# Two stacks of two transformer layers, the second with adaptive modulation

A Trainium2 kernel in raw Bass, and a series of changes to it. Each change is traced through the code, then its result is given.

Weights stream through the four-slot buffer `raw`; ScalarE and VectorE split them into `whi` and `wlo`, and PE forms each product from three matmuls into one of four rotating PSUM banks. `s_low` tells PE that a unit is split, `s_used` that its matmuls are done, and `s_free` that its bank has been read. Beside the feed-forward stages GpSimd loads 144 modulation tiles into a ring, and VectorE's `ada` reduces each of them against both rows of `cs` and writes `mod` with the bias added. In the second stack `norm2` forms `scl` from `mod`, and `ffn2` forms `hgt`, the halved gates that `update` applies to `h`. Instructions on one engine that depend on each other are ordered by semaphores too, often through `chained`.

## The inputs

The reference program's inputs, by name, type and shape:

~~~text
x: float32 [1, 256, 1024]
w_in: float32 [2, 1024, 6912]
attn_sinks: float32 [2, 8]
conv_w: float32 [2, 3, 512]
w_branch_a: float32 [2, 512, 1024]
w_branch_b: float32 [2, 512, 1024]
w_branch_c: float32 [2, 512, 1024]
w_out: float32 [2, 1024, 1024]
ln1_g: float32 [2, 1024]
ln1_b: float32 [2, 1024]
w_ffn_gate: float32 [2, 1024, 2816]
w_ffn_up: float32 [2, 1024, 2816]
w_ffn_down: float32 [2, 2816, 1024]
ln2_g: float32 [2, 1024]
ln2_b: float32 [2, 1024]
c_2: float32 [1, 1024]
ctx_2: float32 [1, 256, 1024]
c_ctx_2: float32 [1024]
w_ada_2: float32 [2, 1024, 9216]
b_ada_2: float32 [2, 9216]
g_ffn1_2: float32 [2, 1024]
w1_ffn1_2: float32 [2, 1024, 2816]
w3_ffn1_2: float32 [2, 1024, 2816]
w2_ffn1_2: float32 [2, 2816, 1024]
g_mix_2: float32 [2, 1024]
w_in_2: float32 [2, 1024, 1952]
w_dw_2: float32 [2, 31, 384]
b_dw_2: float32 [2, 384]
ln_g_conv_2: float32 [2, 384]
ln_b_conv_2: float32 [2, 384]
w_pw_conv_2: float32 [2, 384, 1024]
b_pw_conv_2: float32 [2, 1024]
g_qnorm_2: float32 [2, 384]
w_uq_2: float32 [2, 384, 768]
g_kvnorm_2: float32 [2, 256]
w_ukv_2: float32 [2, 256, 1024]
w_o_mla_2: float32 [2, 512, 1024]
w_fourier_2: float32 [2, 512, 1024]
b_fourier_2: float32 [2, 1024]
w_bgate_2: float32 [2, 1024, 3072]
b_bgate_2: float32 [2, 3072]
w_out_2: float32 [2, 1024, 1024]
g_ffn2_2: float32 [2, 1024]
w1_ffn2_2: float32 [2, 1024, 2816]
w3_ffn2_2: float32 [2, 1024, 2816]
w2_ffn2_2: float32 [2, 2816, 1024]
g_final_2: float32 [1024]
~~~

## The kernel

This version passes the check below. Parts that the changes do not touch are left out, as marked.

~~~python
from contextlib import ExitStack
import numpy as np
import concourse.bass as bass
from concourse import mybir
ALU = mybir.AluOpType
ACT = mybir.ActivationFunctionType
F32 = mybir.dt.float32
F32R = mybir.dt.float32r
AX_X = mybir.AxisListType.X
P = 128
L = 2
D = 1024
DT = D // P
S = 256
QT = S // P
HD = 64
H = 8
FF = 2816
FT = FF // P
CHUNKS = [8, 8, FT - 16]
ALPHA = (2 * L) ** 0.25
LN_EPS = 1e-5
EPS = 1e-6
SLOTS = 4
SLOT = 8 * P
NADA = 9
CT = 3
TAPS = 31
PAD = TAPS // 2
ROPE = 32
QK = HD + ROPE
QLT, KVT = 3, 2
FG = 4
SLOPES = [2.0 ** (-8.0 * (i + 1.0) / (2 * H)) for i in range(2 * H)]
ADA_TILES = L * NADA * DT
BESIDE = {"up00": 2, "up01": 1, "up02": 1, "up10": 1, "up11": 1, "up12": 1, "fup100": 4, "fup101": 4, "fup102": 4,
# ... lines 37 to 59 left out
class Plan:
    def __init__(self):
        self.start, self.count, self.kt, self.offset = {}, {}, [], []
        at = 0
        for name, units in stages():
            self.start[name], self.count[name] = len(self.kt), len(units)
            for kt in units:
                self.kt.append(kt)
                self.offset.append(at)
                at += P * kt * P
        self.units = len(self.kt)
        self.ada, at, loads = {}, 0, [0] * 4
        self.ada_end = []
        for name, n in BESIDE.items():
            iters = self.count[name] // SLOTS
            self.ada[name] = (at, n, tuple(loads), len(self.ada_end))
            self.ada_end += [at + n * (i + 1) for i in range(iters)]
            at += n * iters
            for s in range(n):
                loads[s] += iters
        assert at == ADA_TILES
    def ada_iterations(self, tiles):
        return sum(e < tiles for e in self.ada_end) + 1
    def freed(self, u):
        return u // SLOTS
class Tally:
    def __init__(self, eng, sem):
        self.eng, self.sem, self.n, self.per, self.it = eng, sem, 0, 0, 0
    def add(self, ins, k=1):
        ins.then_inc(self.sem, k)
        self.n += k
        return ins
    def wait(self, k=0):
        self.n += k
        self.eng.wait_ge(self.sem, self.n + self.per * self.it)
    def enter(self, it, per):
        self.it, self.per, self.at = it, per, self.n
    def leave(self, iters):
        assert self.n - self.at == self.per, (self.sem, self.n - self.at, self.per)
        self.n += self.per * (iters - 1)
        self.it = self.per = 0
def repeat(eng, iters, body, tallies):
    if iters <= 0:
        return
# ... lines 104 to 127 left out
DFT, NDFT = columns([("chan", 2 * P), ("tok", QT * 2 * S)])
def program(nc, xT, ctxT, w_stream, w_ada, c_d, par1_d, par2_d, cst0_d, cst1_d, cst2_d, dft_d, out):
    plan = Plan()
    U = plan.start
    T2 = 2 * S
    with ExitStack() as ctx:
        def sem(name):
            return ctx.enter_context(nc.semaphore(name))
        def sb(where, name, shape, dt=F32):
            return where.enter_context(nc.sbuf_tensor(name, shape, dt))
        raw = sb(ctx, "raw", [P, SLOTS, SLOT])
        whi = sb(ctx, "whi", [P, SLOTS, SLOT], F32R)
        wlo = sb(ctx, "wlo", [P, SLOTS, SLOT], F32R)
        cst0 = sb(ctx, "cst0", [P, NCST0])
        cst2 = sb(ctx, "cst2", [P, NCST2])
        par2 = sb(ctx, "par2", [P, NPAR2])
        mod = sb(ctx, "mod", [P, L, NADA * DT, 2])
        h = sb(ctx, "h", [P, DT, T2])
        cs = sb(ctx, "cs", [P, 2, D])
        sums = sb(ctx, "ada_sums", [P, 8])
        small = sb(ctx, "small", [P, 5, H * QT])
        ident, ones = cst0[:, 0:P], cst0[:, P:2 * P]
        ln_eps, rms_eps = cst0[:, 2 * P:2 * P + 1], cst0[:, 2 * P + 1:2 * P + 2]
        one = ExitStack()
        gates = sb(one, "gates", [P, 24, S])
        qa = sb(one, "qa", [P, 4, S])
        ka = sb(one, "ka", [P, S])
        va = sb(one, "va", [P, QT, P])
        qc = sb(one, "qc", [P, 4, S])
# ... lines 157 to 190 left out
        banks = [ctx.enter_context(nc.psum_tensor(f"bank{b}", [P, 512], F32)) for b in range(8)]
# ... lines 192 to 194 left out
        def p2(name, l, n):
            at, _ = PAR2[name]
            return par2[:, at + l * n:at + (l + 1) * n]
        def mods(l, n):
            return mod[:, l, n * DT:(n + 1) * DT, :]
        dist = {k: cst1[:, CST1[f"dist_{k}"][0]:CST1[f"dist_{k}"][0] + QT * S] for k in "ac"}
        cos, sin = cst2[HD:QK, 0:S], cst2[HD:QK, S:2 * S]
        turn = cst2[HD:QK, 2 * S:2 * S + ROPE]
        s_land = [sem(f"unit_landed{s}") for s in range(SLOTS)]
        s_high = sem("unit_high_ready")
        s_low = sem("unit_low_ready")
        s_used = sem("unit_used")
        s_free = [sem(f"bank_read{s}") for s in range(SLOTS)]
        s_ada_land = [sem(f"ada_landed{s}") for s in range(4)]
        s_ada_sum = sem("ada_sums_ready")
        s_ada_mod = sem("ada_modulation_ready")
        s_x = sem("x_landed")
        s_const = sem("constants_landed")
        s_c = sem("c_landed")
        s_dft = sem("dft_landed")
        s_out = sem("out_landed")
        s_dve = sem("dve_step")
        s_val = sem("dve_value_ready")
        s_dop = sem("dve_operand_ready")
        s_split = sem("act_split_ready")
# ... lines 220 to 239 left out
        def after(u):
            return s_free[u % SLOTS], plan.freed(u) + 1
# ... lines 242 to 245 left out
        def _(sp):
            used = Tally(sp, s_used)
            def load(u, it=0, per=0):
                if u >= SLOTS:
                    sp.wait_ge(s_low, u - SLOTS + 1 + per * it)
                n = plan.kt[u] * P
                if per:
                    src = w_stream[bass.ds((plan.offset[u + per] - plan.offset[u]) * it + plan.offset[u], P * n)]
                else:
                    src = w_stream[plan.offset[u]:plan.offset[u] + P * n]
                sp.dma_start(raw[:, u % SLOTS, 0:n], src.rearrange("(p n) -> p n", p=P)).then_inc(s_land[u % SLOTS], 16)
            def run(u0, n, per):
                iters = n // per
                if iters > 1:
                    with sp.Fori(0, iters - 1) as i:
                        for j in range(per):
                            load(u0 + j, i, per)
                for u in range(u0 + max(iters - 1, 0) * per, u0 + n):
                    load(u)
            sp.dma_start(x1[:, :, :], xT.rearrange("p (t s) -> p t s", t=DT)).then_inc(s_x, 16)
            for u in range(SLOTS):
                load(u)
            sp.dma_start(par1[:, :], par1_d).then_inc(s_const, 16)
            sp.dma_start(cst0[:, :], cst0_d).then_inc(s_const, 16)
            sp.dma_start(cst1[:, :], cst1_d).then_inc(s_const, 16)
            sp.dma_start(cst2[:, :], cst2_d).then_inc(s_const, 16)
            sp.dma_start(par2[:, :], par2_d).then_inc(s_const, 16)
            sp.dma_start(h[:, :, 0:S], ctxT.rearrange("p (t s) -> p t s", t=DT)).then_inc(s_const, 16)
            for name, n in plan.count.items():
                per = 12 if name.startswith("bm") else SLOTS
                first = SLOTS if U[name] == 0 else 0
                run(U[name] + first, n - first, per)
                if name.startswith("mix"):
                    sp.wait_ge(s_used, U[name] + 1)
                    sp.dma_start(dft[:, 0:NDFT], dft_d).then_inc(s_dft, 16)
            for m in range(DT):
                sp.wait_ge(s_outv, m + 1)
                sp.dma_start(out[:, m * S:(m + 1) * S], big1[:, m, S:T2]).then_inc(s_out, 16)
            sp.wait_ge(s_out, 16 * DT)
        @block.gpsimd
        def _(pool):
            free = {"up00": ("merge0", 23), "up10": ("merge1", 23), "fup100": ("down12", 7),
                    "fup200": ("bout0", 0), "fup110": ("fdown202", 7)}
            pool.dma_start(cs[:, :, :], c_d.rearrange("p (s d) -> p s d", s=2)).then_inc(s_c, 16)
            for name, (first, per, _, _) in plan.ada.items():
                if name in free:
                    stage, j = free[name]
                    pool.wait_ge(*after(U[stage] + j))
                if name == "fup100":
                    pool.wait_ge(s_mid, DT)
                def load(r, i):
                    n = P * D
                    at = (first + r) * n
                    src = w_ada[at:at + n] if i is None else w_ada[bass.ds(per * n * i + at, n)]
                    to = ring(name)[r]
                    pool.dma_start(to, src.rearrange("(p a b) -> p a b", p=P,
                                                     a=to.shape[1])).then_inc(s_ada_land[r], 16)
                if first:
                    pool.wait_ge(s_ada_sum, 2 * first)
                for r in range(per):
                    load(r, None)
                with pool.Fori(1, plan.count[name] // SLOTS) as i:
                    for r in range(per):
                        pool.wait_ge(s_ada_sum, 2 * per * i + 2 * (first + r + 1 - per))
                        load(r, i)
        @block.scalar
        def _(act):
# ... lines 313 to 322 left out
            def stream(u0, n, per, evac, tallies=()):
                iters = n // per
                def body(i):
                    for j in range(per):
                        high(u0 + j + 2, i, per)
                        evac(j, i)
                repeat(act, iters - 1, body, tallies)
                for j in range(per):
                    high(u0 + n - per + j + 2)
                    evac(j, iters - 1)
# ... lines 333 to 344 left out
            act.wait_ge(s_c, 16)
            sc.activation(cs[:, :, :], cs[:, :, :], ACT.Silu).then_inc(s_aval, 1)
            def attention1(kind, y0):
                val.wait(1)
                for n in range(H * QT):
                    sc.activation(lg[:, n, :], lg[:, n, :], ACT.Exp, bias=small[:, 1, n:n + 1],
                                  scale=HD ** -0.5, accum_out=small[:, 2, n:n + 1]).then_inc(s_aval, 1)
                if kind == "a":
                    sc.activation(small[:, 3, :], small[:, 4, :], ACT.Exp).then_inc(s_aval, 1)
                for n in range(H + 1):
                    if n < H:
                        turned.wait(1)
                        b = banks[6 + n % 2]
                        sc.copy(pt1[:, n % 2, 0:S], b[:, 0:S])
                        sc.copy(pt1[:, n % 2, S + P:2 * S], b[:, S + P:2 * S]).then_inc(s_pt, 1)
                    if n >= 1 and n % 2 == 0:
                        head.wait(1)
                        sc.copy(y1hi[:, y0 + n // 2 - 1, :], banks[n // 2 - 1][:, 0:S]).then_inc(s_ahi, 1)
            def hidden(stage, c, c0, c1, sg, hid, ht):
                u0 = U[f"{stage}{c}"]
                sc.preload_act_table(ACT.Silu)
                def evac(j, i):
                    k = j // 2
                    if j % 2 == 0:
                        done(u0, j, i, 4)
                        sc.activation(sg(k)[:, c0:c1], bank(u0, j)[:, c0:c1], ACT.Silu).then_inc(read(u0, j), 1)
                    else:
                        act.wait_ge(*after_at(u0, j, i, 4))
                        sc.copy(ht[:, 2 * i + k, c0:c1], hid(k)[:, c0:c1]).then_inc(s_ahi, 1)
                stream(u0, plan.count[f"{stage}{c}"], 4, evac)
            def norm1(g, b, last):
                for m in range(0, DT, 2):
                    val.wait(1)
                    sc.activation(lg[:, m:m + 2, :], x1[:, m:m + 2, :], ACT.Square).then_inc(s_sq, 1)
                stat.wait(1)
                sc.activation(rs1, banks[5][:, 0:S], ACT.Sqrt, bias=ln_eps, scale=1.0 / D).then_inc(s_aval, 1)
                for m in range(DT):
                    if m % 2 == 0:
                        val.wait(1)
                    gm, bm = g[:, m:m + 1], b[:, m:m + 1]
                    if last:
                        sc.activation(h[:, m, S:T2], lg[:, m, :], ACT.Identity, bias=bm, scale=gm).then_inc(s_mid, 1)
                    else:
                        sc.activation(x1hi[:, m, :], lg[:, m, :], ACT.Identity, bias=bm, scale=gm)
                        sc.activation(x1[:, m, :], lg[:, m, :], ACT.Identity, bias=bm, scale=gm).then_inc(s_ahi, 1)
# ... lines 390 to 427 left out
            act.wait_ge(s_mid, DT)
            def norm2(l, which, c0, ready):
                for m in range(DT):
                    if ready:
                        act.wait_ge(*after(ready + m))
                    sc.activation(big1[:, m, c0:T2], h[:, m, c0:T2], ACT.Square).then_inc(s_sq, 1)
                stat.wait(1)
                sc.activation(rs2[:, c0:T2], banks[4][:, c0:T2], ACT.Sqrt, bias=rms_eps,
                              scale=1.0 / D).then_inc(s_aval, 1)
                if which is None:
                    return
                for m in range(DT):
                    val.wait(1)
                    for s in range(c0 // S, 2):
                        bs = mods(l, 3 * which)[:, m, s:s + 1]
                        gs = scl[:, which, m, s:s + 1]
                        cols = slice(s * S, (s + 1) * S)
                        sc.activation(uhi[:, m, cols], big1[:, m, cols], ACT.Identity, bias=bs, scale=gs)
                        ins = sc.activation(big1[:, m, cols], big1[:, m, cols], ACT.Identity, bias=bs, scale=gs)
                    ins.then_inc(s_ahi, 1)
            def ffn2(l, f, c0):
                for c, n in enumerate(CHUNKS):
                    hidden(f"fup{f}{l}", c, c0, T2, lambda k: pp[:, k, :], lambda k: pp[:, 2 + k, :], yhi)
                    stream(U[f"fdown{f}{l}{c}"], 8, 4, lambda j, i: None)
            def low_norm(src, n, c0, dst, width):
                for m in range(n):
                    sc.activation(big1[:, 4 + m, c0:T2], src[:, m, c0:T2], ACT.Square).then_inc(s_sq, 1)
                stat.wait(1)
                sc.activation(rs2[:, c0:T2], banks[4][:, c0:T2], ACT.Sqrt, bias=rms_eps,
                              scale=1.0 / width).then_inc(s_aval, 1)
                for m in range(n):
                    val.wait(1)
                    sc.copy(yhi[:, dst[m], c0:T2], src[:, m, c0:T2]).then_inc(s_ahi, 1)
            def attention2(s):
                nk = (s + 1) * S
                N = H * QT
# ... lines 464 to 478 left out
            for l in range(L):
# ... lines 480 to 485 left out
                for j in range(16):
# ... lines 487 to 490 left out
                    if j >= 13:
                        sc.activation(acc[:, j - 13, cc:T2], src, ACT.Sigmoid).then_inc(read(u0, j), 1)
                    else:
                        to = (big2[:, j, cc:T2] if j < 4 else big1[:, j - 4, cc:T2] if j < 6 else
                              vt[:, 3, cc:T2] if j == 6 else vt[:, j - 7, cc:T2] if j < 10 else
                              big2[:, 4 + j - 10, cc:T2])
                        sc.copy(to, src).then_inc(read(u0, j), 1)
                N = FG * (2 - c0 // S)
                for n in range(N + 1):
# ... lines 500 to 537 left out
                sc.activation(rs2[:, c0:T2], banks[5][:, c0:T2], ACT.Sqrt, bias=rms_eps,
                              scale=1.0 / (CT * P)).then_inc(s_aval, 1)
                lng, lnb = p2("ln_g", l, CT), p2("ln_b", l, CT)
                for m in range(CT):
# ... lines 542 to 549 left out
                def evac_g2(j, i):
                    if j % 2 == 0:
                        br, m = j % 6 // 2, 2 * i + j // 6
                        done(u3, j, i, 12)
                        sc.activation(pp[:, br, c0:T2], bank(u3, j)[:, c0:T2], ACT.Sigmoid,
                                      bias=bg[:, bass.ds(br * DT + m, 1)]).then_inc(read(u3, j), 1)
                stream(u3, 6 * DT, 12, evac_g2)
                for m in range(DT):
# ... lines 558 to 564 left out
        def _(dve):
# ... lines 566 to 568 left out
            def low(u, it=0, per=0):
                if u >= plan.units:
                    return
                dve.wait_ge(s_high, u + 1 + per * it)
                n = plan.kt[u] * P
                ve.tensor_tensor(wlo[:, u % SLOTS, 0:n], raw[:, u % SLOTS, 0:n],
                                 whi[:, u % SLOTS, 0:n].bitcast(F32), ALU.subtract).then_inc(s_low, 1)
            def stream(u0, n, per, evac, tallies=()):
                iters = n // per
                def body(i):
                    for j in range(per):
                        low(u0 + j + 2, i, per)
                        evac(j, i)
                repeat(dve, iters - 1, body, tallies)
                for j in range(per):
                    low(u0 + n - per + j + 2)
                    evac(j, iters - 1)
            def done(u0, j, i, per):
                dve.wait_ge(s_used, u0 + j + per * i + 1)
            def bank(u0, j):
                return banks[(u0 + j) % SLOTS]
            def read(u0, j):
                return s_free[(u0 + j) % SLOTS]
            def rest(dst, src, hi):
                ve.tensor_tensor(dst, src, hi.bitcast(F32), ALU.subtract).then_inc(s_split, 1)
            def chained(ins):
                step.add(ins)
                step.wait()
            nothing = lambda j, i: None
            low(0)
            low(1)
            for m in range(DT):
                ahi.wait(1)
                rest(x1lo[:, m, :], x1[:, m, :], x1hi[:, m, :])
            aval.wait(1)
            def ada(name, j, i):
                first, per, loads, before = plan.ada[name]
                for o in range(2 * per):
                    if o * 4 // (2 * per) != j:
                        continue
                    r, s = o // 2, o % 2
                    if s == 0:
                        dve.wait_ge(s_ada_land[r], 16 * i + 16 * (loads[r] + 1))
                    if o == 0 and not (isinstance(i, int) and before + i == 0):
                        dve.wait_ge(s_ada_mod, i + before)
                    if not (isinstance(i, int) and first + o + i == 0):
                        dve.wait_ge(s_ada_sum, 2 * per * i + (2 * first + o))
                    out_ = waste2 if name[0] == "f" else waste1
                    ve.tensor_tensor_reduce(out_, ring(name)[r],
                                            cs[:, s, :].rearrange("p (a b) -> p a b", a=out_.shape[1]), 1.0, 0.0,
                                            ALU.mult, ALU.add, sums[:, o:o + 1]).then_inc(s_ada_sum, 1)
                if j == 3:
                    dve.wait_ge(s_ada_sum, 2 * per * i + 2 * (first + per))
                    ve.tensor_tensor(
                        mod[:, :, :, :].rearrange("p l t s -> p (l t) s")[:, bass.ds(per * i + first, per), :],
                        sums[:, 0:2 * per].rearrange("p (t s) -> p t s", s=2),
                        par2[:, bass.ds(per * i + (first + PAR2["b_ada"][0]), per)].unsqueeze(2)
                        .to_broadcast([P, per, 2]), ALU.add).then_inc(s_ada_mod, 1)
            def attention1(kind, l, y0):
                for hh in range(H):
                    score.wait(1)
                    slope = SLOPES[hh if kind == "a" else H + hh]
                    step.add(ve.scalar_tensor_tensor(lg[:, 2 * hh:2 * hh + 2, :], dist[kind].rearrange("p (t s) -> p t s", t=2), -slope * HD ** 0.5,
                                                     banks[4 + hh % 2][:, :].rearrange("p (t s) -> p t s", t=2), ALU.mult, ALU.add))
                    step.wait()
                    ve.tensor_reduce(small[:, 0, 2 * hh:2 * hh + 2], lg[:, 2 * hh:2 * hh + 2, :], AX_X,
                                     ALU.max).then_inc(s_sread, 1)
                dve.wait_ge(s_sread, sread[0] + H)
                sread[0] += H
                if kind == "a":
                    sinks = p1("sinks", l, H * QT)
                    chained(ve.tensor_scalar(small[:, 3, :], sinks, HD ** 0.5, None, ALU.mult))
                    chained(ve.tensor_tensor(small[:, 0, :], small[:, 0, :], small[:, 3, :], ALU.max))
                    chained(ve.tensor_scalar(small[:, 1, :], small[:, 0, :], -HD ** -0.5, None, ALU.mult))
                    ve.tensor_tensor(small[:, 4, :], sinks, small[:, 1, :], ALU.add).then_inc(s_val, 1)
                else:
                    ve.tensor_scalar(small[:, 1, :], small[:, 0, :], -HD ** -0.5, None, ALU.mult).then_inc(s_val, 1)
                if kind == "a":
                    aval.wait(H * QT + 1)
                    chained(ve.tensor_tensor(small[:, 2, :], small[:, 2, :], small[:, 3, :], ALU.add))
                else:
                    aval.wait(H * QT)
                chained(ve.reciprocal(small[:, 2, :], small[:, 2, :]))
                for hh in range(H):
                    for n in (2 * hh, 2 * hh + 1):
                        ins = ve.tensor_scalar(lg[:, n, :], lg[:, n, :], small[:, 2, n:n + 1], None, ALU.mult)
                    ins.then_inc(s_prob, 1)
                for j in range(H // 2):
                    ahi.wait(1)
                    rest(y1lo[:, y0 + j, :], banks[j][:, 0:S], y1hi[:, y0 + j, :])
# ... lines 659 to 676 left out
            def hidden(stage, c, c0, c1, sg, hid, hi, lo):
                name = f"{stage}{c}"
                u0 = U[name]
                def evac(j, i):
                    k = j // 2
                    if j % 2:
                        dve.wait_ge(*after_at(u0, j - 1, i, 4))
                        done(u0, j, i, 4)
                        ve.tensor_tensor(hid(k)[:, c0:c1], sg(k)[:, c0:c1], bank(u0, j)[:, c0:c1],
                                         ALU.mult).then_inc(read(u0, j), 1)
                        ahi.wait(1)
                        rest(lo[:, 2 * i + k, c0:c1], hid(k)[:, c0:c1], hi[:, 2 * i + k, c0:c1])
                    if name in plan.ada:
                        ada(name, j, i)
                stream(u0, plan.count[name], 4, evac, [(ahi, 2)])
            def norm1(last):
                mean.wait(1)
                for m in range(0, DT, 2):
                    ve.scalar_tensor_tensor(x1[:, m:m + 2, :], banks[4][:, 0:S].unsqueeze(1).to_broadcast([P, 2, S]),
                                            -1.0 / D, x1[:, m:m + 2, :], ALU.mult, ALU.add).then_inc(s_val, 1)
                aval.wait(1)
                chained(ve.reciprocal(rs1, rs1))
                for m in range(0, DT, 2):
                    ve.tensor_tensor(lg[:, m:m + 2, :], x1[:, m:m + 2, :],
                                     rs1.unsqueeze(1).to_broadcast([P, 2, S]), ALU.mult).then_inc(s_val, 1)
                if last:
                    return
                for m in range(DT):
                    ahi.wait(1)
                    rest(x1lo[:, m, :], x1[:, m, :], x1hi[:, m, :])
            def residual1(u0, first):
                def evac(j, i):
                    done(u0, j, i, 4)
# ... lines 710 to 717 left out
            for l in range(L):
# ... lines 719 to 726 left out
                def evac_m(j, i):
# ... lines 728 to 731 left out
                    if br == 2:
                        dve.wait_ge(*after_at(u0, j, i, 12))
                        mg = lg[:, 3 + (j // 3) % 2, :]
                        chained(ve.tensor_tensor(lg[:, 0, :], lg[:, 0, :], lg[:, 1, :], ALU.add))
                        ve.tensor_tensor(mg, lg[:, 0, :], lg[:, 2, :], ALU.add).then_inc(s_val, 1)
                        ahi.wait(1)
                        rest(x1lo[:, m, :], mg, x1hi[:, m, :])
                stream(u0, 24, 12, evac_m, [(ahi, 4), (step, 4)])
                residual1(U[f"out{l}"], True)
                norm1(False)
                for c, n in enumerate(CHUNKS):
                    hidden(f"up{l}", c, 0, S, lambda k: lg[:, k, :], lambda k: lg[:, 2 + k, :], y1hi, y1lo)
                    residual1(U[f"down{l}{c}"], c == 0)
                norm1(l == L - 1)
            dve.wait_ge(s_mid, DT)
            def norm2(l, which, c0):
                if which is not None:
                    w = 3 * which
                    dve.wait_ge(s_ada_mod, plan.ada_iterations(DT * (NADA * l + w + 2)))
                    gn = p2(("g_ffn1", "g_mix", "g_ffn2")[which], l, DT)
                    chained(ve.scalar_tensor_tensor(scl[:, which, :, :], mods(l, w + 1), 1.0,
                                                    gn.unsqueeze(2).to_broadcast([P, DT, 2]), ALU.add, ALU.mult))
                aval.wait(1)
                chained(ve.reciprocal(rs2[:, c0:T2], rs2[:, c0:T2]))
                for m in range(DT):
                    if which is None:
                        ve.scalar_tensor_tensor(big1[:, m, c0:T2], h[:, m, c0:T2], p2("g_final", 0, DT)[:, m:m + 1],
                                                rs2[:, c0:T2], ALU.mult, ALU.mult).then_inc(s_outv, 1)
                    else:
                        ve.tensor_tensor(big1[:, m, c0:T2], h[:, m, c0:T2], rs2[:, c0:T2],
                                         ALU.mult).then_inc(s_val, 1)
                if which is None:
                    return
                for m in range(DT):
                    ahi.wait(1)
                    rest(ulo[:, m, c0:T2], big1[:, m, c0:T2], uhi[:, m, c0:T2])
            def update(u0, c0, gate):
                def evac(j, i):
                    done(u0, j, i, 4)
                    m = 4 * i + j
                    for s in range(c0 // S, 2):
                        cols = slice(s * S, (s + 1) * S)
                        ins = ve.scalar_tensor_tensor(h[:, m, cols], bank(u0, j)[:, cols], gate(m, s), h[:, m, cols],
                                                      ALU.mult, ALU.add)
                    ins.then_inc(read(u0, j), 1)
                stream(u0, 8, 4, evac)
            def ffn2(l, f, c0):
                for c, n in enumerate(CHUNKS):
                    hidden(f"fup{f}{l}", c, c0, T2, lambda k: pp[:, k, :], lambda k: pp[:, 2 + k, :], yhi, ylo)
                    if c == 0:
                        part = {"1": 2, "2": 8}[f]
                        dve.wait_ge(s_ada_mod, plan.ada_iterations(DT * (NADA * l + part + 1)))
                        chained(ve.tensor_scalar(hgt[:, int(f) - 1, :, :], mods(l, part), 0.5, None, ALU.mult))
                    update(U[f"fdown{f}{l}{c}"], c0,
                           lambda m, s: hgt[:, int(f) - 1, :, :].rearrange("p t s -> p (t s)")[:, bass.ds(2 * m + s, 1)])
            def low_norm(src, n, c0, dst, g):
                aval.wait(1)
                chained(ve.reciprocal(rs2[:, c0:T2], rs2[:, c0:T2]))
                for m in range(n):
                    ve.scalar_tensor_tensor(src[:, m, c0:T2], src[:, m, c0:T2], g[:, m:m + 1], rs2[:, c0:T2],
                                            ALU.mult, ALU.mult).then_inc(s_val, 1)
                for m in range(n):
                    ahi.wait(1)
                    rest(ylo[:, dst[m], c0:T2], src[:, m, c0:T2], yhi[:, dst[m], c0:T2])
            def attention2(s):
                nk = (s + 1) * S
                N = H * QT
# ... lines 799 to 817 left out
            for l in range(L):
# ... lines 819 to 824 left out
                if l == 0:
                    dve.wait_ge(s_used, u0 + 1)
                    step.add(ve.memset(vpad[:, :, :, :], 0.0))
                for j in range(16):
                    low(u0 + j + 2)
                    if j >= 13:
                        dve.wait_ge(*after(u0 + j))
                        s0 = c0 // S
                        step.add(ve.tensor_tensor(
# ... lines 834 to 846 left out
                ve.tensor_tensor(big1[HD:QK, 6, 0:S], big1[HD:QK, 6, 0:S], big1[HD:QK, 7, 0:S],
                                 ALU.add).then_inc(s_val, 1)
                for u in range(U[f"kv{l}"], U[f"kv{l}"] + 8 + H):
                    low(u + 2)
# ... lines 851 to 857 left out
                ve.tensor_tensor(big1[HD:QK, :, S:T2], big1[HD:QK, :, S:T2],
                                 pp[HD:QK, :, :].rearrange("p b (a t) -> p (b a) t", a=2), ALU.add).then_inc(s_dop, 1)
                wd = p2("w_dw", l, TAPS * CT)
                bd = p2("b_dw", l, CT)
                s0 = c0 // S
                for k in range(TAPS):
                    for m in range(CT):
                        a = acc[:, m, c0:T2].rearrange("p (s t) -> p s t", t=S)
                        v = vpad[:, m, s0:2, k:k + S]
                        wk = wd[:, k * CT + m:k * CT + m + 1]
                        dve.wait_ge(s_dve, step.n - (CT - 1) if k else step.n)
                        if k == 0:
                            step.add(ve.tensor_scalar(a, v, wk, bd[:, m:m + 1], ALU.mult, ALU.add))
# ... lines 871 to 877 left out
                for m in range(CT):
                    ve.scalar_tensor_tensor(acc[:, m, c0:T2], banks[4][:, c0:T2], -1.0 / (CT * P), acc[:, m, c0:T2],
                                            ALU.mult, ALU.add).then_inc(s_val, 1)
                aval.wait(1)
                chained(ve.reciprocal(rs2[:, c0:T2], rs2[:, c0:T2]))
# ... lines 883 to 889 left out
                def evac_m2(j, i):
                    if j % 2 == 0:
                        return
                    br, m = j % 6 // 2, 2 * i + j // 6
                    dve.wait_ge(*after_at(u3, j - 1, i, 12))
                    done(u3, j, i, 12)
                    bias = by[br][:, bass.ds(m, 1)] if br in by else 0.0
                    t = 3 * (j // 6)
                    ve.scalar_tensor_tensor(big2[:, t + br, c0:T2], bank(u3, j)[:, c0:T2], bias, pp[:, br, c0:T2],
                                            ALU.add, ALU.mult).then_inc(read(u3, j), 1)
                    if br == 2:
                        dve.wait_ge(*after_at(u3, j, i, 12))
                        chained(ve.tensor_tensor(big2[:, t, c0:T2], big2[:, t, c0:T2], big2[:, t + 1, c0:T2], ALU.add))
                        ve.tensor_tensor(big1[:, m, c0:T2], big2[:, t, c0:T2], big2[:, t + 2, c0:T2],
                                         ALU.add).then_inc(s_val, 1)
                stream(u3, 6 * DT, 12, evac_m2, [(step, 2)])
                for m in range(DT):
# ... lines 907 to 914 left out
        def _(pe):
            te = nc.tensor
            split, sq, dop, aop, prob, pt = (Tally(pe, s) for s in (s_split, s_sq, s_dop, s_aop, s_prob, s_pt))
            def unit(u0, j, i, per, hi, lo, c0, c1, ready=False):
                u = u0 + j
                pe.wait_ge(s_low, u + 1 + per * i)
                if plan.freed(u):
                    pe.wait_ge(s_free[u % SLOTS], plan.freed(u) + per // SLOTS * i)
                out_ = banks[u % SLOTS][:, c0:c1]
                for k in range(plan.kt[u]):
                    if ready:
                        split.wait(1)
                    w = slice(k * P, (k + 1) * P)
                    te.matmul(out_, whi[:, u % SLOTS, w], hi(k)[:, c0:c1], start=k == 0, stop=False)
                    te.matmul(out_, whi[:, u % SLOTS, w], lo(k)[:, c0:c1], start=False, stop=False)
                    ins = te.matmul(out_, wlo[:, u % SLOTS, w], hi(k)[:, c0:c1], start=False,
                                    stop=k == plan.kt[u] - 1)
                ins.then_inc(s_used, 1)
            def unit_v(u, hi, lo, tt):
                pe.wait_ge(s_low, u + 1)
                pe.wait_ge(s_free[u % SLOTS], plan.freed(u))
                for t in range(tt):
                    out_ = banks[u % SLOTS][:, t * P:(t + 1) * P]
# ... lines 938 to 945 left out
            def stream(u0, n, per, hi, lo, c0, c1, ready=False):
                iters = n // per
                first = 0
                if ready:
                    for j in range(per):
                        unit(u0, j, 0, 0, lambda k: hi(j, k), lambda k: lo(j, k), c0, c1, ready=j == 0)
                    first = 1
                def body(i):
                    for j in range(per):
                        unit(u0 + first * per, j, i, per, lambda k: hi(j, k), lambda k: lo(j, k), c0, c1)
                repeat(pe, iters - first, body, [])
# ... lines 957 to 991 left out
            def norm1(u):
                for m in range(DT):
                    pe.wait_ge(*after(u + m))
                    ins = te.matmul(banks[4][:, 0:S], ones, x1[:, m, :], start=m == 0, stop=m == DT - 1)
                ins.then_inc(s_mean, 1)
                for m in range(DT):
                    if m % 2 == 0:
                        sq.wait(1)
                    ins = te.matmul(banks[5][:, 0:S], ones, lg[:, m, :], start=m == 0, stop=m == DT - 1)
                ins.then_inc(s_stat, 1)
            for l in range(L):
# ... lines 1003 to 1016 left out
                stream(U[f"merge{l}"], 24, 12, lambda j, k: y1hi[:, 4 * (j % 3) + k, :],
                       lambda j, k: y1lo[:, 4 * (j % 3) + k, :], 0, S)
                stream(U[f"out{l}"], 8, 4, x1h, x1l, 0, S, ready=True)
                norm1(U[f"out{l}"])
                for c, n in enumerate(CHUNKS):
                    stream(U[f"up{l}{c}"], 2 * n, 4, x1h, x1l, 0, S, ready=c == 0)
                    stream(U[f"down{l}{c}"], 8, 4, tile(y1hi), tile(y1lo), 0, S, ready=True)
                norm1(U[f"down{l}{len(CHUNKS) - 1}"])
            u2h, u2l = tile(uhi), tile(ulo)
            def add_up(bank_, n, c0, src):
                for m in range(n):
                    sq.wait(1)
                    ins = te.matmul(bank_[:, c0:T2], ones, src(m)[:, c0:T2], start=m == 0, stop=m == n - 1)
                ins.then_inc(s_stat, 1)
            def ffn2(l, f, c0):
                for c, n in enumerate(CHUNKS):
                    stream(U[f"fup{f}{l}{c}"], 2 * n, 4, u2h, u2l, c0, T2, ready=c == 0)
                    stream(U[f"fdown{f}{l}{c}"], 8, 4, tile(yhi), tile(ylo), c0, T2, ready=True)
            def attention2(s):
                nk = (s + 1) * S
                N = H * QT
# ... lines 1038 to 1060 left out
                        turn_(n)
                    if n:
                        outputs(n - 1)
                    if n + 2 < N:
                        scores(n + 2)
                split.wait(4)
            for l in range(L):
                last = l == L - 1
                c0 = S if last else 0
                add_up(banks[4], DT, 0, lambda m: big1[:, m, :])
                ffn2(l, "1", 0)
                add_up(banks[4], DT, 0, lambda m: big1[:, m, :])
                u0 = U[f"mix{l}"]
                for j in range(16):
                    unit(u0, j, 0, 0, lambda k: uhi[:, k, :], lambda k: ulo[:, k, :], 0 if 4 <= j < 7 or j == 0 else c0, T2,
                         ready=j == 0)
                pe.wait_ge(s_dft, 16 * (l + 1))
                pe.wait_ge(*after(u0 + 15))
                N = FG * (2 - c0 // S)
                for n in range(N + 1):
                    if n < N:
# ... lines 1082 to 1087 left out
                    if n:
# ... lines 1089 to 1091 left out
                        b = (n - 1) % 2
                        for t in range(QT):
                            for part in range(2):
                                at = 2 * P + (2 * t + part) * S
                                ins = te.matmul(banks[6 + b][:, 0:S],
                                                big1[:, 2 + b, t * S + part * P:t * S + (part + 1) * P],
                                                dft[:, at:at + S], start=t + part == 0, stop=t + part == 2)
                        ins.then_inc(s_head, 1)
                split.wait(2)
                add_up(banks[4], KVT, 0, lambda m: big1[:, 4 + m, :])
                add_up(banks[4], QLT, c0, lambda m: big1[:, 4 + m, :])
                te.matmul(banks[5][HD:QK, 0:S], turn, vt[HD:QK, 3, S:T2], start=True, stop=True).then_inc(s_rot, 1)
                u0 = U[f"kv{l}"]
                split.wait(KVT)
                kvh, kvl = (lambda k: yhi[:, k, :]), (lambda k: ylo[:, k, :])
                for j in range(8):
                    if j < 4:
                        unit(u0, j, 0, 0, kvh, kvl, 0, T2)
                    else:
                        unit_v(u0 + j, kvh, kvl, 4)
                u0 = U[f"q{l}"]
                split.wait(QLT)
                aop.wait(1)
                qt_ = [2, 3, 8]
# ... lines 1116 to 1118 left out
                for hh in range(H):
                    at = S * (hh % 2)
                    ins = te.matmul(banks[4 + hh // 2][HD:QK, at:at + S], turn, big1[HD:QK, hh, S:T2],
                                    start=True, stop=True)
                ins.then_inc(s_rot, 1)
                dop.wait(1)
                dop.wait(1)
                for s in range(c0 // S, 2):
                    attention2(s)
                for m in range(CT):
                    ins = te.matmul(banks[4][:, c0:T2], ones, acc[:, m, c0:T2], start=m == 0, stop=m == CT - 1)
                ins.then_inc(s_mean, 1)
                add_up(banks[5], CT, c0, lambda m: big1[:, m, :])
                split.wait(CT)
                rows_of = ((uhi, ulo, 0), (ychi, yclo, 0), (uhi, ulo, 0), (yhi, ylo, 0), (uhi, ulo, 0), (yhi, ylo, 4))
                stream(U[f"bm{l}"], 6 * DT, 12, lambda j, k: rows_of[j % 6][0][:, rows_of[j % 6][2] + k, :],
                       lambda j, k: rows_of[j % 6][1][:, rows_of[j % 6][2] + k, :], c0, T2)
                stream(U[f"bout{l}"], 8, 4, u2h, u2l, c0, T2, ready=True)
                add_up(banks[4], DT, c0, lambda m: big1[:, m, :])
                ffn2(l, "2", c0)
            add_up(banks[4], DT, S, lambda m: big1[:, m, :])
def tiles(w, cols=P):
    k, n = w.shape
    return np.ascontiguousarray(w.reshape(k // P, P, n // cols, cols).transpose(2, 1, 0, 3)).reshape(n // cols, -1)
def by_feature(v):
    return np.moveaxis(v.reshape(v.shape[:-1] + (v.shape[-1] // P, P)), -1, 0).reshape(P, -1)
def weight_stream(a):
    out = []
    for l in range(L):
        w = a["w_in"][l]
        q = w[:, 0:512].reshape(D, 2, 4, HD).transpose(0, 2, 1, 3).reshape(D, 512)
        out += [tiles(q), tiles(w[:, 512:768]), tiles(w[:, 2304:3840]), tiles(w[:, 768:2304]), tiles(w[:, 3840:])]
        br = [tiles(a[f"w_branch_{x}"][l]) for x in "abc"]
        out += [b[m] for m in range(DT) for b in br]
# ... lines 1153 to 1220 left out
def kernel(**inputs):
# ... lines 1222 to 1227 left out
    args = [nc.dram_tensor(f"in_{n}", v.shape, _mybir.dt.from_np(v.dtype), kind="ExternalInput").ap()
            for n, v in arrays.items()]
    args.append(nc.dram_tensor("outT", (P, DT * S), _mybir.dt.float32, kind="ExternalOutput").ap())
# ... lines 1231 to 1235 left out
~~~

## The check

Each version is built for the chip and then run in the instruction-level simulator with its race detector on. The run must end, and the outputs must be finite and agree with the reference within bounds. A version can fail by a data race (a PSUM bank conflict among them), a semaphore race, a deadlock, NaN or inf, wrong values, a read of memory that it has not written, or a refusal by the build. The simulator fills memory that was never written with NaN and refuses most reads of bytes that still belong to an earlier tile.

## Change 1, to the kernel above

~~~diff
--- before.py
+++ after.py
@@ -747,10 +747,11 @@
             def norm2(l, which, c0):
                 if which is not None:
                     w = 3 * which
-                    dve.wait_ge(s_ada_mod, plan.ada_iterations(DT * (NADA * l + w + 2)))
                     gn = p2(("g_ffn1", "g_mix", "g_ffn2")[which], l, DT)
                     chained(ve.scalar_tensor_tensor(scl[:, which, :, :], mods(l, w + 1), 1.0,
                                                     gn.unsqueeze(2).to_broadcast([P, DT, 2]), ALU.add, ALU.mult))
+                    if which != 1:
+                        chained(ve.tensor_scalar(hgt[:, which // 2, :, :], mods(l, w + 2), 0.5, None, ALU.mult))
                 aval.wait(1)
                 chained(ve.reciprocal(rs2[:, c0:T2], rs2[:, c0:T2]))
                 for m in range(DT):
~~~

The change drops the `s_ada_mod` wait ahead of the `scl` computation in DVE's `norm2` and adds there, for both feed-forward norms, a computation of `hgt` that `ffn2` still repeats. Two things are to be checked: whether every `mod` tile of `mods(l, w + 2)` is written before `norm2` reads it, and whether the `mods(l, w + 1)` read stays ordered after its `ada` writes without that wait.

`ada` is called from `hidden` under the stage's own name, and its addition is what writes `mod`. By `BESIDE` and `CHUNKS` (16, 16 and 12 units, so 4, 4 and 3 iterations) the `up0` stages write 8 + 4 + 3 tiles, the `up1` stages 4 + 4 + 3 and the `fup10` stages 16 + 16 + 12. Tiles 0 to 69 are issued when `fup102` ends.

In layer 0, `which == 0` reads tiles 16 to 23 for `hgt`, which the first stack wrote. With `which == 2`, `w` is 6 and `mods(l, w + 2)` is tiles 64 to 71. This call produces the `uhi` and `ulo` that `fup200` multiplies, so DVE runs it ahead of that stage's `hidden`, where tiles 70 and 71 are first written. The new `tensor_scalar` reads both tiles unwritten.

The `scl` read is not at fault. It takes tiles 56 to 63 there, and `dve.wait_ge(s_ada_mod, i + before)` in the last `fup102` iteration has confirmed tiles through 65.

Verdict: it reads memory that it has not written, or goes out of bounds.

Result: the version read memory that it had not written, or went out of bounds.

~~~text
RuntimeError: Attempt to read data for sbuf tensor mod (id: 12) accessed memory that's partially uninitialized
~~~

## Change 2, to the kernel above

~~~diff
--- before.py
+++ after.py
@@ -747,7 +747,6 @@
             def norm2(l, which, c0):
                 if which is not None:
                     w = 3 * which
-                    dve.wait_ge(s_ada_mod, plan.ada_iterations(DT * (NADA * l + w + 2)))
                     gn = p2(("g_ffn1", "g_mix", "g_ffn2")[which], l, DT)
                     chained(ve.scalar_tensor_tensor(scl[:, which, :, :], mods(l, w + 1), 1.0,
                                                     gn.unsqueeze(2).to_broadcast([P, DT, 2]), ALU.add, ALU.mult))
@@ -779,9 +778,9 @@
                 for c, n in enumerate(CHUNKS):
                     hidden(f"fup{f}{l}", c, c0, T2, lambda k: pp[:, k, :], lambda k: pp[:, 2 + k, :], yhi, ylo)
                     if c == 0:
-                        part = {"1": 2, "2": 8}[f]
-                        dve.wait_ge(s_ada_mod, plan.ada_iterations(DT * (NADA * l + part + 1)))
-                        chained(ve.tensor_scalar(hgt[:, int(f) - 1, :, :], mods(l, part), 0.5, None, ALU.mult))
+                        dve.wait_ge(s_ada_sum, 2 * (plan.ada[f"fup2{l}0" if f == "2" and not l else f"fup1{l}0"][0]))
+                        chained(ve.tensor_scalar(hgt[:, int(f) - 1, :, :], mods(l, 3 * int(f) - 1 if f == "1" else 8),
+                                                 0.5, None, ALU.mult))
                     update(U[f"fdown{f}{l}{c}"], c0,
                            lambda m, s: hgt[:, int(f) - 1, :, :].rearrange("p t s -> p (t s)")[:, bass.ds(2 * m + s, 1)])
             def low_norm(src, n, c0, dst, g):
~~~

The change removes the `s_ada_mod` wait from DVE's `norm2` and makes `ffn2` wait on `s_ada_sum` instead before it computes `hgt`. Two things are to be checked: whether the `mod` tiles that `norm2` reads for `scl` are complete and ordered by other waits, and whether the `s_ada_sum` wait, with those inside `ada`, covers the additions that write the `mod` tiles read for `hgt`.

By `BESIDE` and `CHUNKS` the `up0`, `up1` and `fup10` stages carry 15, 11 and 44 tiles, ending at 26 and 70. Layer 0's `scl` reads tiles 8–15, 32–39 and 56–63. Each `ada` iteration after the very first runs `dve.wait_ge(s_ada_mod, i + before)` ahead of its first reduction, so at most tile 25 or tiles 66–69 are unconfirmed there. In layer 1 the removed wait counted DVE's own additions, so they already stood ahead of it; PE awaits `update`'s `s_free` before the `s_used` that DVE awaits, which confirms them.

`hgt` follows `hidden` of chunk 0. Tiles 16–23 precede `fup100`, whose first `s_ada_mod` wait covers all 26. Tiles 64–71 reach into `fup200`, which starts at 70; its fourth iteration waits for the first three, which include 70 and 71. The `s_ada_sum` thresholds 52 and 140 are already met.

In layer 1, `free` opens no ring after `fup110`, whose three chunks hold at most 44 tiles, so it starts at tile 100 or above. Tiles 88–95 precede it, and 136–143 are confirmed through `fdown112`.

Verdict: it passes the check.

Result: the version passed the check.

## Change 3, on top of change 2

~~~diff
--- before.py
+++ after.py
@@ -69,11 +69,9 @@
                 at += P * kt * P
         self.units = len(self.kt)
         self.ada, at, loads = {}, 0, [0] * 4
-        self.ada_end = []
         for name, n in BESIDE.items():
             iters = self.count[name] // SLOTS
-            self.ada[name] = (at, n, tuple(loads), len(self.ada_end))
-            self.ada_end += [at + n * (i + 1) for i in range(iters)]
+            self.ada[name] = (at, n, tuple(loads))
             at += n * iters
             for s in range(n):
                 loads[s] += iters
@@ -207,7 +205,6 @@
         s_free = [sem(f"bank_read{s}") for s in range(SLOTS)]
         s_ada_land = [sem(f"ada_landed{s}") for s in range(4)]
         s_ada_sum = sem("ada_sums_ready")
-        s_ada_mod = sem("ada_modulation_ready")
         s_x = sem("x_landed")
         s_const = sem("constants_landed")
         s_c = sem("c_landed")
@@ -287,7 +284,7 @@
             free = {"up00": ("merge0", 23), "up10": ("merge1", 23), "fup100": ("down12", 7),
                     "fup200": ("bout0", 0), "fup110": ("fdown202", 7)}
             pool.dma_start(cs[:, :, :], c_d.rearrange("p (s d) -> p s d", s=2)).then_inc(s_c, 16)
-            for name, (first, per, _, _) in plan.ada.items():
+            for name, (first, per, _) in plan.ada.items():
                 if name in free:
                     stage, j = free[name]
                     pool.wait_ge(*after(U[stage] + j))
@@ -602,28 +599,22 @@
                 rest(x1lo[:, m, :], x1[:, m, :], x1hi[:, m, :])
             aval.wait(1)
             def ada(name, j, i):
-                first, per, loads, before = plan.ada[name]
+                first, per, loads = plan.ada[name]
                 for o in range(2 * per):
                     if o * 4 // (2 * per) != j:
                         continue
                     r, s = o // 2, o % 2
+                    n = per * i + (first + r)
                     if s == 0:
                         dve.wait_ge(s_ada_land[r], 16 * i + 16 * (loads[r] + 1))
-                    if o == 0 and not (isinstance(i, int) and before + i == 0):
-                        dve.wait_ge(s_ada_mod, i + before)
                     if not (isinstance(i, int) and first + o + i == 0):
-                        dve.wait_ge(s_ada_sum, 2 * per * i + (2 * first + o))
+                        dve.wait_ge(s_ada_sum, 2 * per * i + 2 * first + o)
                     out_ = waste2 if name[0] == "f" else waste1
-                    ve.tensor_tensor_reduce(out_, ring(name)[r],
-                                            cs[:, s, :].rearrange("p (a b) -> p a b", a=out_.shape[1]), 1.0, 0.0,
-                                            ALU.mult, ALU.add, sums[:, o:o + 1]).then_inc(s_ada_sum, 1)
-                if j == 3:
-                    dve.wait_ge(s_ada_sum, 2 * per * i + 2 * (first + per))
-                    ve.tensor_tensor(
-                        mod[:, :, :, :].rearrange("p l t s -> p (l t) s")[:, bass.ds(per * i + first, per), :],
-                        sums[:, 0:2 * per].rearrange("p (t s) -> p t s", s=2),
-                        par2[:, bass.ds(per * i + (first + PAR2["b_ada"][0]), per)].unsqueeze(2)
-                        .to_broadcast([P, per, 2]), ALU.add).then_inc(s_ada_mod, 1)
+                    b_ada = par2[:, bass.ds(n + PAR2["b_ada"][0], 1)]
+                    ve.tensor_tensor_reduce(
+                        out_, ring(name)[r], cs[:, s, :].rearrange("p (a b) -> p a b", a=out_.shape[1]), 1.0, b_ada,
+                        ALU.mult, ALU.add, mod[:, :, :, :].rearrange("p l t s -> p (l t s)")[:, bass.ds(2 * n + s, 1)]
+                    ).then_inc(s_ada_sum, 1)
             def attention1(kind, l, y0):
                 for hh in range(H):
                     score.wait(1)
@@ -1022,7 +1013,7 @@
                     stream(U[f"down{l}{c}"], 8, 4, tile(y1hi), tile(y1lo), 0, S, ready=True)
                 norm1(U[f"down{l}{len(CHUNKS) - 1}"])
             u2h, u2l = tile(uhi), tile(ulo)
-            def add_up(bank_, n, c0, src):
+            def sums(bank_, n, c0, src):
                 for m in range(n):
                     sq.wait(1)
                     ins = te.matmul(bank_[:, c0:T2], ones, src(m)[:, c0:T2], start=m == 0, stop=m == n - 1)
@@ -1066,9 +1057,9 @@
             for l in range(L):
                 last = l == L - 1
                 c0 = S if last else 0
-                add_up(banks[4], DT, 0, lambda m: big1[:, m, :])
+                sums(banks[4], DT, 0, lambda m: big1[:, m, :])
                 ffn2(l, "1", 0)
-                add_up(banks[4], DT, 0, lambda m: big1[:, m, :])
+                sums(banks[4], DT, 0, lambda m: big1[:, m, :])
                 u0 = U[f"mix{l}"]
                 for j in range(16):
                     unit(u0, j, 0, 0, lambda k: uhi[:, k, :], lambda k: ulo[:, k, :], 0 if 4 <= j < 7 or j == 0 else c0, T2,
@@ -1097,8 +1088,8 @@
                                                 dft[:, at:at + S], start=t + part == 0, stop=t + part == 2)
                         ins.then_inc(s_head, 1)
                 split.wait(2)
-                add_up(banks[4], KVT, 0, lambda m: big1[:, 4 + m, :])
-                add_up(banks[4], QLT, c0, lambda m: big1[:, 4 + m, :])
+                sums(banks[4], KVT, 0, lambda m: big1[:, 4 + m, :])
+                sums(banks[4], QLT, c0, lambda m: big1[:, 4 + m, :])
                 te.matmul(banks[5][HD:QK, 0:S], turn, vt[HD:QK, 3, S:T2], start=True, stop=True).then_inc(s_rot, 1)
                 u0 = U[f"kv{l}"]
                 split.wait(KVT)
@@ -1127,15 +1118,15 @@
                 for m in range(CT):
                     ins = te.matmul(banks[4][:, c0:T2], ones, acc[:, m, c0:T2], start=m == 0, stop=m == CT - 1)
                 ins.then_inc(s_mean, 1)
-                add_up(banks[5], CT, c0, lambda m: big1[:, m, :])
+                sums(banks[5], CT, c0, lambda m: big1[:, m, :])
                 split.wait(CT)
                 rows_of = ((uhi, ulo, 0), (ychi, yclo, 0), (uhi, ulo, 0), (yhi, ylo, 0), (uhi, ulo, 0), (yhi, ylo, 4))
                 stream(U[f"bm{l}"], 6 * DT, 12, lambda j, k: rows_of[j % 6][0][:, rows_of[j % 6][2] + k, :],
                        lambda j, k: rows_of[j % 6][1][:, rows_of[j % 6][2] + k, :], c0, T2)
                 stream(U[f"bout{l}"], 8, 4, u2h, u2l, c0, T2, ready=True)
-                add_up(banks[4], DT, c0, lambda m: big1[:, m, :])
+                sums(banks[4], DT, c0, lambda m: big1[:, m, :])
                 ffn2(l, "2", c0)
-            add_up(banks[4], DT, S, lambda m: big1[:, m, :])
+            sums(banks[4], DT, S, lambda m: big1[:, m, :])
 def tiles(w, cols=P):
     k, n = w.shape
     return np.ascontiguousarray(w.reshape(k // P, P, n // cols, cols).transpose(2, 1, 0, 3)).reshape(n // cols, -1)
~~~

The change has `ada` reduce straight into `mod` with `b_ada` as the starting value, drops the separate addition and `s_ada_mod`, and renames PE's `add_up` to `sums`. Two things are to be checked: whether `tensor_tensor_reduce` takes the per-partition `b_ada` and writes column `2 * n + s` correctly, and whether `s_ada_sum` alone orders every `mod` write before its readers.

In the version it starts from, the reduction began at `0.0` into `sums` column `o`, and an addition put that plus the `par2` column at `per * i + first + r` past `PAR2["b_ada"][0]` into `mod`. `b_ada` is the same column, one value per partition; the Trainium skill's VectorE page lets a scalar operand be `[P, 1]`. Flattened as `(l t s)`, tile `n` and row `s` sit at `2 * n + s`, so each entry gets the same sum and bias.

Each reduction waits for `2 * per * i + 2 * first + o`, the count of all earlier ones, so only a stage's last write is unconfirmed. Layer 0's `scl` tiles 8–15, 32–39 and 56–63 lie below tiles 25 and 69. `hgt` waits for 52, covering 16–23, and 140, covering tiles through 69; later `fup200` reductions confirm 70 and 71.

In layer 1, `free` opens no ring after `fup110`, whose chunks hold at most 44 tiles, so its threshold is at least 200, beyond 88–95. The remaining reads in layer 1 follow the `s_free` and `s_used` waits of `fdown` updates.

Verdict: it passes the check.

Result: the version passed the check.

## Change 4, on top of change 3

~~~diff
--- before.py
+++ after.py
@@ -76,8 +76,6 @@
             for s in range(n):
                 loads[s] += iters
         assert at == ADA_TILES
-    def ada_iterations(self, tiles):
-        return sum(e < tiles for e in self.ada_end) + 1
     def freed(self, u):
         return u // SLOTS
 class Tally:
@@ -142,7 +140,6 @@
         mod = sb(ctx, "mod", [P, L, NADA * DT, 2])
         h = sb(ctx, "h", [P, DT, T2])
         cs = sb(ctx, "cs", [P, 2, D])
-        sums = sb(ctx, "ada_sums", [P, 8])
         small = sb(ctx, "small", [P, 5, H * QT])
         ident, ones = cst0[:, 0:P], cst0[:, P:2 * P]
         ln_eps, rms_eps = cst0[:, 2 * P:2 * P + 1], cst0[:, 2 * P + 1:2 * P + 2]
@@ -741,6 +738,8 @@
                     gn = p2(("g_ffn1", "g_mix", "g_ffn2")[which], l, DT)
                     chained(ve.scalar_tensor_tensor(scl[:, which, :, :], mods(l, w + 1), 1.0,
                                                     gn.unsqueeze(2).to_broadcast([P, DT, 2]), ALU.add, ALU.mult))
+                    if which != 1:
+                        chained(ve.tensor_scalar(hgt[:, which // 2, :, :], mods(l, w + 2), 0.5, None, ALU.mult))
                 aval.wait(1)
                 chained(ve.reciprocal(rs2[:, c0:T2], rs2[:, c0:T2]))
                 for m in range(DT):
@@ -768,10 +767,6 @@
             def ffn2(l, f, c0):
                 for c, n in enumerate(CHUNKS):
                     hidden(f"fup{f}{l}", c, c0, T2, lambda k: pp[:, k, :], lambda k: pp[:, 2 + k, :], yhi, ylo)
-                    if c == 0:
-                        dve.wait_ge(s_ada_sum, 2 * (plan.ada[f"fup2{l}0" if f == "2" and not l else f"fup1{l}0"][0]))
-                        chained(ve.tensor_scalar(hgt[:, int(f) - 1, :, :], mods(l, 3 * int(f) - 1 if f == "1" else 8),
-                                                 0.5, None, ALU.mult))
                     update(U[f"fdown{f}{l}{c}"], c0,
                            lambda m, s: hgt[:, int(f) - 1, :, :].rearrange("p t s -> p (t s)")[:, bass.ds(2 * m + s, 1)])
             def low_norm(src, n, c0, dst, g):
~~~

The change deletes `ada_iterations` and the `sums` tensor, and moves the `hgt` computation from `ffn2`, where it followed an `s_ada_sum` wait, into `norm2` without one. Two things are to be checked: whether the `hgt` slice written at `which // 2` is the one `update` reads for that `f`, and whether `ada` has written every tile of `mods(l, w + 2)` before `norm2` reads it.

`norm2` writes `hgt[:, which // 2, :, :]`: slot 0 for `which == 0` and slot 1 for `which == 2`. `update` reads `hgt[:, int(f) - 1, :, :]`: slot 0 for "1" and slot 1 for "2". The slots agree, and `chained` completes each write before DVE goes on.

In layer 0, `which == 0` reads tiles 16 to 23. The `up0` and `up1` stages wrote 15 + 11 tiles, and each reduction's `s_ada_sum` wait confirms the ones before it. With `which == 2`, `w` is 6 and `mods(l, w + 2)` is tiles 64 to 71. The `fup10` stages add 16 + 16 + 12 tiles, which brings `mod` to tiles 0 through 69.

Tiles 70 and 71 are reduced into `mod` by `ada` inside `hidden` for `fup200`. DVE runs this same `norm2` ahead of that `hidden`, so the stage follows the read. The removed lines read these tiles after `hidden` of chunk 0; the new line reads them before it, and four of its sixteen columns are still unwritten then.

Verdict: it reads memory that it has not written, or goes out of bounds.

Result: the version read memory that it had not written, or went out of bounds.

~~~text
RuntimeError: Attempt to read data for sbuf tensor mod (id: 12) accessed memory that's partially uninitialized
~~~
